# A change to a kernel

A Trainium2 kernel in raw Bass. Each change is traced through the code before it is run; then its result is given, and at the end why.

## The inputs

From the reference program:

~~~python
D_MODEL = 1024
BATCH = 1
SEQ = 512
DEPTH = 2
N_A_LAYERS = DEPTH // 2
N_B_LAYERS = DEPTH - N_A_LAYERS
D_SSM = D_MODEL
SSM_GROUP = 16
N_GROUPS = D_SSM // SSM_GROUP
STATE = 64
N_HEADS = 16
HEAD_DIM = 64
D_ATT = N_HEADS * HEAD_DIM
D_FF = 2816
CONV_W = 3
Q_BLOCK = 128
EPS = 1e-6
DT_MIN = 1e-3
DT_MAX = 1e-1
CTX_LEN = 256
GRID_W = 64
ROPE_BASE = 10000.0
GQA_HEADS = 8
GQA_KV_HEADS = 2
GQA_HEAD_DIM = 64
MLA_HEADS = 8
MLA_Q_RANK = 256
MLA_KV_RANK = 128
MLA_NOPE_DIM = 64
MLA_ROPE_DIM = 32
MLA_V_DIM = 64
ATTN_WIDTH = GQA_HEADS * GQA_HEAD_DIM + MLA_HEADS * MLA_V_DIM
ATTN_SPLITS = (GQA_HEADS * GQA_HEAD_DIM, GQA_KV_HEADS * GQA_HEAD_DIM, GQA_KV_HEADS * GQA_HEAD_DIM,
               MLA_Q_RANK, MLA_KV_RANK, MLA_ROPE_DIM, ATTN_WIDTH)
ATTN_IN = (GQA_HEADS + 2 * GQA_KV_HEADS) * GQA_HEAD_DIM + MLA_Q_RANK + MLA_KV_RANK + MLA_ROPE_DIM + ATTN_WIDTH
HY_WIDTH = D_MODEL
HY_ORDER = 2
HY_SHORT = 3
HY_BANDS = 16
HY_EMB = 1 + 2 * HY_BANDS
HY_FFN = 64
def setup_inputs(seed=0):
    out = dict(first_inputs(seed))
    for name, value in second_inputs(seed + 1).items():
        if name != "x":
            out[name + "_2"] = value
    return out
def setup_inputs(seed=0):
    import zlib
    import numpy as np
    out = dict(_drawn_inputs(seed))
    spreads = {}
    factors = {'norm_mix': 5.403,
     'norm_ffn': 2.794,
     'norm_kv': 5.363,
     'norm_final': 2.871,
     'ssm_a_re': 8.0,
     'ssm_b_re': 3.208,
     'ssm_b_im': 3.172,
     'ssm_c_re': 3.218,
     'ssm_c_im': 3.164,
     'ffn_conv_b': 8.0,
     'ctx_2': 3.129,
     'ada_b_2': 4.483,
     'norm_w_2': 4.952,
     'attn_q_norm_2': 8.0,
     'attn_k_norm_2': 8.0,
     'mla_q_norm_2': 8.0,
     'mla_kv_norm_2': 8.0,
     'hy_conv_b_2': 21.495,
     'hy_ffn_b1_2': 4.393,
     'hy_ffn_b2_2': 3.472,
     'hy_freq_2': 8.0}
    for name, (base, spread) in spreads.items():
        noise = np.random.default_rng([zlib.crc32(name.encode()), seed]).standard_normal(out[name].shape)
        drawn = base * np.exp(spread * noise) if base else spread * noise
        out[name] = __import__('jax').numpy.asarray(drawn.astype(out[name].dtype))
    for name, factor in factors.items():
        out[name] = (out[name] * factor).astype(out[name].dtype)
    return out
~~~

## The kernel

This version passes the check below. Parts that the changes do not touch are left out, as marked.

~~~python
from contextlib import ExitStack
import numpy as np
import concourse.bass as bass
from concourse import mybir
ALU = mybir.AluOpType
ACT = mybir.ActivationFunctionType
AX = mybir.AxisListType
F32 = mybir.dt.float32
F32R = mybir.dt.float32r
P = 128
D = 1024
KT = D // P
L = 512
LC = 256
LA = LC + L
F = 2816
FT = F // P
# ... lines 18 to 27 left out
HALVES = 2 * FT + 3 * KT
# ... lines 29 to 38 left out
for _name, _w in (("mix0", 8), ("mix1", 8), ("ffn0", 8), ("ffn1", 8), ("kv", 8), ("final", 8), ("nw0", 8),
# ... lines 40 to 46 left out
def build(nc, A, out):
    ctx = ExitStack()
    with ctx:
# ... lines 50 to 57 left out
        rms = sb("rms", L)
# ... lines 59 to 62 left out
        with nc.sbuf_tensor("Hb", [P, KT * L], F32) as Hb, nc.sbuf_tensor("ring", [P, SLOTS * PANEL], F32) as ring, \
                nc.sbuf_tensor("big", [P, BIG], F32) as big:
            pass
        with nc.sbuf_tensor("h_hi", [P, KT * L], F32R) as h_hi, nc.sbuf_tensor("raw", [P, 4 * HALF], F32) as raw, \
                nc.sbuf_tensor("h_lo", [P, KT * L], F32R) as h_lo, nc.sbuf_tensor("f_hi", [P, FT * L], F32R) as f_hi, \
                nc.sbuf_tensor("f_lo", [P, FT * L], F32R) as f_lo, nc.sbuf_tensor("w_hi", [P, 2 * HALF], F32R) as w_hi, \
# ... lines 69 to 86 left out
        S = {n: sem(n) for n in (
            "consts_in", "x_in0", "x_in1", "x_in2", "x_in3", "ssm_in", "sq_ready", "sq_used", "h_ready", "x_ready",
# ... lines 89 to 97 left out
            "neg_ready", "lat_hi", "lat_lo", "g_hi", "g_lo", "z_hi", "z_lo", "sp_hi", "sp_lo", "k_zeroed", "k_alone0", "k_alone1",
# ... lines 99 to 102 left out
            "zs_ready", "z_ready", "gate2", "out_done", "ctx_in", "dft_in", "result_out", "kpe_ready", "qkv_ready",
# ... lines 104 to 146 left out
        def w_parts(n):
            w, q = half_width[n], n % 2
            if HALVES_AT["lat"] <= n < HALVES_AT["wo2"]:
                return f_lo[:, 8192 + HALF * q:8192 + HALF * q + w], w_hi[:, HALF * q:HALF * q + w]
            if HALVES_AT["wo2"] <= n < HALVES_AT["hy"]:
                at = (4096 + HALF * q, (6144, 0)[q])
            else:
                return [v[:, HALF * q:HALF * q + w] for v in (w_hi, w_lo)]
            return [f_hi[:, a:a + w] for a in at]
        def half_panel(pe, src, kts):
            n = len(half_read)
            half_width.append(kts * P)
            after = raw_after[n % 4] if n - half_first[0] < 4 else [(S["w_lo"], n - 3)]
            loads.append([src, raw[:, (n % 4) * HALF:(n % 4) * HALF + kts * P], raw_full[n % 4], after])
            pe.wait_ge(S["w_lo"], n + 1)
            return [w.rearrange("p (k n) -> p k n", k=kts) for w in w_parts(n)]
        def enter_halves(gate):
            half_first[0] = len(half_read)
            half_gate[half_first[0]] = gate
            for i in range(4):
                raw_after[i] = occupant[i // 2]
        def leave_halves(h_read):
            n = len(half_read)
            occupant[0] = occupant[1] = [(S["w_lo"], n)]
# ... lines 171 to 177 stand in the diff
        def split_buf(name, k):
            return sq[:, (2 + k % 2) * L:(3 + k % 2) * L] if name == "nw1" else scr[:, (k % 4) * L:(k % 4 + 1) * L]
        NW1_ROWS = ((0, 1, 2), (3, 4, 5), (6, 7))
        SPLIT_AT = {n: KT * i for i, n in enumerate(("ffn0", "kv", "mix1", "ffn1", "nw1"))}
        FACTOR_LATER = ("ffn0", "kv", "ffn1")
        def sm_scale(n):
            return (HD ** -0.5) if n < 32 else 96 ** -0.5
        GATED_AT = (32, 34, 36, 38, 48, 56, 64)
        def sm_head(n):
            return 2 * (n // 8) + n % 2, (n // 2) % 4
        def values_read(n):
            p_ = n // 2
            return full(("o2", p_ // 2)) if p_ % 2 else (S["o2_part"], p_ // 2 + 1)
        block = ctx.enter_context(nc.Block())
        def bigv(at, w):
            return big[:, at:at + w]
        P1, P2, XS, CAO = 0, 8192, 16384, 20544
        BA = bigv(P1, 8192).rearrange("p (r g m) -> p r g m", r=2, g=GH)
# ... lines 196 to 217 left out
        HHI, HLO = (h[:, :].rearrange("p (k t) -> p k t", k=KT) for h in (h_hi, h_lo))
# ... lines 219 to 221 left out
        H_PARTS = {"ffn0": (LATE_HI, LATE_LO), "kv": (LATE_HI, LATE_LO), "mix1": (HHI, HLO), "ffn1": (HHI, HLO),
                   "nw1": (HHI, HLO), "wo2": (HHI, HLO),
# ... lines 224 to 270 left out
        HA = bigv(0, KT * LA).rearrange("p (k t) -> p k t", k=KT)
        XC = Hb[:, 0:KT * LC].rearrange("p (k t) -> p k t", k=KT)
        LAT_HI = [f_hi[:, 6144 + k * L:6144 + (k + 1) * L] for k in range(KT)]
        LAT_LO = [v[:, at:at + L] for v, at in [(f_hi, 10240), (f_hi, 10752)] + [(f_lo, k * L) for k in range(5)] +
# ... lines 275 to 280 left out
        QA = Hb[:, 2048:4096].rearrange("p (k t) -> p k t", k=4)
# ... lines 282 to 329 left out
        def norm_src(name):
            if name == "ctx":
                return [XC[:, k, :] for k in range(KT)], LC, "ones", D
            if name[:2] == "q_":
                return [QA[:, int(name[2]), :]], L, "blk", HD
            if name == "kc":
                return [KA2[:, 0:LC]], LC, "blk", HD
            if name == "kl":
                return [KA2[:, LC:LA]], L, "blk", HD
            if name == "cq":
                return [CQ[:, k, :] for k in range(2)], L, "ones", 2 * P
            if name == "cc":
                return [CKV[:, 0:LC]], LC, "ones", P
            if name == "cl":
                return [CKV[:, LC:LA]], L, "ones", P
            return [X[:, k, :] for k in range(KT)], L, "ones", D
        R_RELEASE = {"final": ("x_normed", 8), "nw0": ("lat_scaled", 8), "ctx": ("ctx_ready", 8),
                     "final2": ("out_done", 8)}
        WIDE_NORMS = ("mix0", "ffn0", "kv", "ffn1", "ctx", "nw0", "nw1", "final2")
        SUMMED = {"ffn0": 8, "kv": 16, "ffn1": 24, "nw0": 40, "nw1": 58, "final2": 66}
        def sq_of(name, k):
            if name in ("mix0", "ffn0", "ffn1"):
# ... lines 352 to 355 left out
                return sq[:, 0:L] if k == 0 else sq[:, (2 + k % 2) * L:(3 + k % 2) * L]
            slot = 1 + (k - 1) % 3 if k else 0
            if name == "nw1":
                return bigv(L * (2 + slot), L)
            return sq[:, slot * L:(slot + 1) * L]
        def squares_kept(name):
            return {"ffn0": KT, "ffn1": KT, "nw0": 2}.get(name, 3)
        SUM_COLS = ffn_buf[:, 0:32 * (KT + 2)].rearrange("p (k n) -> p k n", k=KT + 2)
        WEIGHTED = sq[:, L:2 * L]
        def rows_of(name):
            if name == "final":
                return rows_of("nw0")
            i, n = WIDE_NORMS.index(name), norm_src(name)[1]
            if name == "ctx":
                return scr[0:n // 4, 3 * L:3 * L + P]
            return rms[0:n // 4, (i % 2) * P:(i % 2 + 1) * P]
        def sq_sums(name, k):
            n = 0
            for other in SUMMED:
# ... lines 375 to 381 stand in the diff
            nh = [0]
            def keep_clock(n, bank=None):
                b = turn[0] % 8 if bank is None else bank
                if n and last_release[b]:
                    pe.wait_ge(*last_release[b])
                for _ in range(n):
                    pe.matmul(psum[:, b, 0:256], mat("ident"), mats[:, 0:256], start=True, stop=True)
            def sum_product(o, w, v, first, last):
                for j in range(4):
                    i = pe.matmul(o[32 * j:32 * j + 32, 0:P], w, v[:, j * P:(j + 1) * P], start=first, stop=last,
                                  skip_group_check=True)
                return i
            def sums_before(name):
                o = take(pe, ("norm", name))
                pe.wait_ge(S["sq_sum"], sq_sums(name, KT - 2))
                ones = SUM_COLS[:, KT, :] if name == "nw0" else mat("ones")[:, 0:32]
                sum_product(o, ones, sq_of(name, 0), True, False)
                if name == "nw0":
                    sum_product(o, SUM_COLS[:, KT + 1, :], WEIGHTED, False, False)
            def sums_last(name):
# ... lines 402 to 404 left out
                fills(sum_product(ps(("norm", name)), w, sq_of(name, KT - 1), False, True), ("norm", name))
            def factor(name):
                def mid(t):
# ... lines 408 to 410 left out
                    if t == 1:
# ... lines 412 to 415 left out
                        spread(name)
                return mid
            def norm(name):
                src, n, m, _ = norm_src(name)
                o = take(pe, ("norm", name))
                for k in range(len(src)):
                    pe.wait_ge(S["sq_ready"], n_sq[0] + 1)
                    n_sq[0] += 1
                    if name in WIDE_NORMS:
                        for j in range(n // P):
                            i = pe.matmul(o[32 * j:32 * j + 32, 0:P], mat("ones")[:, 0:32],
                                          sq_of(name, k)[:, j * P:(j + 1) * P], start=k == 0, stop=k == len(src) - 1, skip_group_check=True)
                    else:
                        i = pe.matmul(o[:, 0:n], mat(m), sq[:, (k % 4) * L:(k % 4) * L + n], start=k == 0,
                                      stop=k == len(src) - 1)
                    if k < len(src) - 1 and name != "ctx":
                        i.then_inc(S["sq_used"], 1)
                fills(i, ("norm", name))
                if name in WIDE_NORMS and name not in ("mix0", "ctx", "nw1"):
                    spread(name)
            def spread(name):
                key, r, n = ("rb", name), R_RELEASE.get(name), norm_src(name)[1]
                keep_clock(3 if name == "final2" else 0)
                o = take(pe, key, release=r and (S[r[0]], r[1]))
                pe.wait_ge(S["rn_ready"], WIDE_NORMS.index("nw0" if name == "final" else name) + 1)
                for j in range(n // P):
                    at = 32 * j + 16 * (name == "nw0")
                    pick = mat("ident")[0:n // 4, at:at + 1].broadcast_to([n // 4, P])
                    i = pe.matmul(o[:, j * P:(j + 1) * P], pick, rows_of(name), start=True, stop=True)
                fills(i, key)
            def x_release(base, m):
                return None if base is None else (S["x_ready"], base + m + 1)
            def lin(name, w, nb, src, kts=KT, wait=None, n=L, ms=2, x_base=None, beside=None):
                for p_ in range(nb):
                    s, wp = panel(pe, w[p_][:, :], kts)
                    for m in range(ms):
                        key = (name, ms * p_ + m)
                        o = take(pe, key, release=x_release(x_base, ms * p_ + m))
                        for k in range(kts):
                            if wait and p_ == 0 and m == 0:
                                wait(k)
                            i = pe.matmul(o[:, 0:n], wp[:, k, m * P:(m + 1) * P], src(k), start=k == 0,
                                          stop=k == kts - 1)
                        fills(i, key)
                        if beside:
                            beside(ms * p_ + m)
                    panel_done(s, full(key))
            def h_wait(k):
                pe.wait_ge(S["h_ready"], nh[0] + k + 1)
            for nb in range(4):
                s, wp = panel(pe, A["ssm_w_in"][nb][:, :], KT)
                for jt in range(2):
                    key = ("u", nb, jt)
                    o = take(pe, key, bank=(2 + 2 * nb + jt) % 4)
                    for jj in range(2):
                        for k in range(KT):
                            if nb == 0 and jt == 0 and jj == 0:
                                h_wait(k)
# ... lines 474 to 477 left out
                    if nb == 0 and jt == 0:
                        pe.wait_ge(S["consts_in"], 16)
                        norm("mix0")
# ... lines 481 to 485 left out
            nh[0] += 8
# ... lines 487 to 566 left out
            def lin_split(key_of, w, tiles, hi_wait, lo_wait, beside=None, x_base=None, h=(HHI, HLO), mid=None):
                h_of, l_of = [(lambda k, v=v: v[k] if isinstance(v, list) else v[:, k, :]) for v in h]
                for t in range(tiles):
                    key = key_of(t)
                    o = take(pe, key, release=x_release(x_base, t))
                    hi, lo = half_panel(pe, w[t][:, :], KT)
                    for k in range(KT):
                        if t == 0:
                            hi_wait(k)
                        pe.matmul(o, hi[:, k, :], h_of(k), start=k == 0, stop=False)
                        pe.matmul(o, lo[:, k, :], h_of(k), start=False, stop=False)
                    if mid:
                        mid(t)
                    for k in range(KT):
                        if t == 0:
                            lo_wait(k)
                        i = pe.matmul(o, hi[:, k, :], l_of(k), start=False, stop=k == KT - 1)
                    fills(i, key)
                    half_read.append(full(key))
                    if beside:
                        beside(t)
# ... lines 588 to 592 left out
            lin_split(lambda t: ("glu", t), A["ssm_w_glu"], 16, lambda k: pe.wait_ge(S["yt_hi"], k + 1),
# ... lines 594 to 601 left out
            def ffn(l):
                def beside(t):
                    if t % 2 and 1 <= t // 2 <= ADA_UP:
                        ada_turn(ADA_UP1 * l + t // 2 - 1)
                lin_split(lambda t: (f"up{l}", t), A[f"ffn_w_up{l}"], 2 * FT, h_hi_wait(f"ffn{l}"), h_lo_wait(f"ffn{l}"), beside,
                          h=H_PARTS[f"ffn{l}"], mid=factor(f"ffn{l}"))
                for m in range(KT):
                    key = (f"down{l}", m)
                    o = take(pe, key, release=x_release(8 + 16 * l, m))
                    for kc in range(3):
                        kn = min(KT, FT - KT * kc)
                        hi, lo = half_panel(pe, A[f"ffn_w_down{l}"][m][:, kc * HALF:kc * HALF + kn * P], kn)
                        for k in range(kn):
                            kk = KT * kc + k
# ... lines 616 to 620 left out
                        if kc < 2:
                            i.then_inc(S["w_read"], 1)
                            half_read.append((S["w_read"], 16 * l + 2 * m + kc + 1))
# ... lines 624 to 628 left out
                    if m == 3 and l:
                        norm("ctx")
                    if m == 5 and l:
                        spread("ctx")
            ffn(0)
            lin_split(lambda t: ("k", t), A["kv_k"], 8, h_hi_wait("kv"), h_lo_wait("kv"), h=H_PARTS["kv"],
                      mid=factor("kv"), beside=lambda t: ada_turn(ADA_UP + 7) if t == 1 else None)
            for c in range(2):
                tiles = [take(pe, ("v", c, t)) for t in range(4)]
                for q in range(4):
                    hi, lo = half_panel(pe, A["kv_v"][4 * c + q][:, :], KT)
# ... lines 640 to 653 left out
            lin_split(lambda t: ("q", t), A["attn_w_q"], 8, h_hi_wait("mix1"), h_lo_wait("mix1"),
# ... lines 655 to 737 left out
            lin_split(lambda t: ("wo", t), A["attn_w_o"], 8, o_wait, o_wait, x_base=16, h=(LATE_HI, LATE_LO))
# ... lines 739 to 742 left out
            kv_s, kvp = panel(pe, A["in_kv"][0][:, :], KT)
            ckv_s, ckvp = panel(pe, A["in_ckv"][0][:, :], KT, width=192)
            lat = lambda k: HA[:, k, LC:LA]
            ctx_k = lambda k: XC[:, k, :]
            def keys(what, seg, src, n):
                wp, c0, c1, r0 = {"ka": (kvp, 0, P, 0), "ckv": (ckvp, 0, P, 0), "kpe": (ckvp, P, 192, 64)}[what]
                o = take(pe, (what, seg))
                for k in range(KT):
                    i = pe.matmul(o[r0:r0 + c1 - c0, 0:n], wp[:, k, c0:c1], src(k), start=k == 0, stop=k == KT - 1)
                fills(i, (what, seg))
            def token_values(seg, src, n):
                o = take(pe, ("va", seg))
                for t_ in range(n // P):
                    for k in range(KT):
                        i = pe.matmul(o[:, t_ * P:(t_ + 1) * P], src(k)[:, t_ * P:(t_ + 1) * P], kvp[:, k, P:2 * P],
                                      start=k == 0, stop=k == KT - 1)
                fills(i, ("va", seg))
            pe.wait_ge(S["ctx_ready"], 8)
            sums_before("nw0")
            keys("ka", 0, ctx_k, LC)
            sums_last("nw0")
# ... lines 764 to 774 stand in the diff
            lat_hi, lat_lo = (lambda k: pe.wait_ge(S["lat_hi"], k + 1)), (lambda k: pe.wait_ge(S["lat_lo"], k + 1))
            lin_split(lambda t: ("cq", t), A["in_cq"], 2, lat_hi, lat_lo, beside=lambda m: norm(SMALL_NORMS[2]) if m else None,
                      h=(LAT_HI, LAT_LO))
            keys("kpe", 0, ctx_k, LC)
            keys("ckv", 1, lat, L)
# ... lines 780 to 787 stand in the diff
            for t in (4, 0, 1, 2, 3):
                key = ("rot", t)
                o = take(pe, key, bank=t)
                fills(pe.matmul(o, mat("rope"), QA[:, t, :] if t < 4 else KA2[:, LC:LA], start=True, stop=True), key)
            s, wp = panel(pe, A["mla_w_uq"][0][:, :], 2, width=1024)
            def queries(key, c, bank):
                o = take(pe, key, bank=bank)
                for k in range(2):
                    i = pe.matmul(o, wp[:, k, c * P:(c + 1) * P], CQ[:, k, :], start=k == 0, stop=k == 1)
                fills(i, key)
            for t in range(4):
                queries(("qm", t), t, bank=(5, 6, 7, 0)[t])
            for g in range(2):
                queries(("qpe", g), 4 + g, bank=(5, 7)[g])
                queries(("qturn", g), 6 + g, bank=(6, 4)[g])
            panel_done(s, full(("qturn", 1)))
            s, wp = panel(pe, A["mla_w_ukv"][0][:, :], 1, width=1024)
            for t in range(4):
                for seg, (a, b) in enumerate(((0, LC), (LC, LA))):
# ... lines 807 to 893 left out
            lin_split(lambda t: ("wo2", t), A["attn_w_out"], 8, lambda k: pe.wait_ge(S["g_hi"], k + 1),
                      lambda k: pe.wait_ge(S["g_lo"], k + 1), beside=hidden, x_base=32, h=H_PARTS["wo2"])
            leave_halves(full(("wo2", 7)))
# ... lines 897 to 920 left out
            spread("nw1")
# ... lines 922 to 991 left out
            lin_split(lambda t: (f"z{t // 8}" if t < 24 else "zg", t % 8), A["hy_in"], 32, h_hi_wait("nw1"), h_lo_wait("nw1"),
                      beside=convolve)
            lin_split(lambda t: ("wo3", t), A["hy_w_out"], 8, lambda k: pe.wait_ge(S["z_hi"], k + 1),
# ... lines 995 to 998 left out
            spread("final2")
        @block.sync
        def _(sp):
            def put(dst, src, s):
                sp.dma_start(dst, src).then_inc(S[s], 16)
            put(SM[:, 0:3, :], A["ssm_a"][:, :, :], "ssm_in")
            put(cols[:, :], A["cols"][:, :], "cols_in")
            for i in range(2):
                put(X[:, 2 * i:2 * i + 2, :], A["x"][:, 2 * i:2 * i + 2, :], f"x_in{i}")
            for n, (src, dst, landed, after) in enumerate(loads):
                if n == 1:
                    for i in range(2, 4):
                        put(X[:, 2 * i:2 * i + 2, :], A["x"][:, 2 * i:2 * i + 2, :], f"x_in{i}")
                    put(BRAW[:, :, :, :], A["ssm_b"][:, :, :, :], "bc_in")
                    put(CC[:, :, :, :], A["ssm_c"][:, :, :, :], "bc_in")
                    put(mats[:, :], A["mats"][:, :], "consts_in")
# ... lines 1015 to 1026 left out
        def _(act):
# ... lines 1028 to 1034 left out
            def norm(name, ready=None, then=None, mid=None):
                src, n, _, d = norm_src(name)
                if name in WIDE_NORMS:
                    act.preload_act_table_set("sqrt_and_others")
                if name in WIDE_NORMS[2:]:
                    act.wait_ge(*full(("rb", WIDE_NORMS[WIDE_NORMS.index(name) - 2])))
                for k, s in enumerate(src):
                    if ready:
                        ready(k)
                    if k >= 4:
                        act.wait_ge(S["sq_used"], n_used[0] + k - 3)
                    act.activation(sq[:, (k % 4) * L:(k % 4) * L + n], s, ACT.Square).then_inc(S["sq_ready"], 1)
                n_used[0] += len(src) - 1
                if then is not None:
                    split_hi(then)
                if mid is not None:
                    split_hi(mid)
                act.wait_ge(*full(("norm", name)))
                if name in WIDE_NORMS:
                    dst = rows_of(name)
                    o = ps(("norm", name))[0:n // 4, 0:P]
                else:
                    dst, o = rms[:, 0:n], ps(("norm", name))[:, 0:n]
                frees(act.activation(dst, o, ACT.Sqrt, bias=eps[0:o.shape[0], :], scale=1.0 / d), ("norm", name))
                if then is not None:
                    split_hi(then + 1)
# ... lines 1061 to 1063 left out
            def evac(key, dst, src=None, func=ACT.Copy, **kw):
                act.wait_ge(*full(key))
                frees(act.activation(dst, ps(key) if src is None else src, func, **kw), key)
            def split_hi(n):
                act.wait_ge(raw_full[n % 4], 16 * (n // 4 + 1))
                for w in half_gate.get(n, []):
                    act.wait_ge(*w)
                if n >= 2:
                    act.wait_ge(*half_read[n - 2])
                w = half_width[n]
                act.activation(w_parts(n)[0], raw[:, (n % 4) * HALF:(n % 4) * HALF + w], ACT.Copy).then_inc(S["w_hi"], 1)
# ... lines 1075 to 1087 left out
            def root(name):
                if name not in ("nw0", "nw1", "final2"):
                    act.preload_act_table_set("sqrt_and_others")
                act.wait_ge(*full(("norm", name)))
                frees(act.activation(rows_of(name), ps(("norm", name))[:, 0:P], ACT.Sqrt,
                                     bias=col("eps") if name == "nw0" else eps, scale=1.0 / D), ("norm", name))
# ... lines 1094 to 1098 left out
            def context_root():
                act.wait_ge(*full(("norm", "ctx")))
                frees(act.activation(rows_of("ctx"), ps(("norm", "ctx"))[0:LC // 4, 0:P], ACT.Sqrt,
                                     bias=eps[0:LC // 4, :], scale=1.0 / D), ("norm", "ctx"))
# ... lines 1103 to 1118 left out
            act.wait_ge(*full(("norm", "mix0")))
            frees(act.activation(rows_of("mix0"), ps(("norm", "mix0"))[:, 0:P], ACT.Sqrt, bias=eps, scale=1.0 / D),
                  ("norm", "mix0"))
# ... lines 1122 to 1138 left out
            for t in range(8):
                evac(("U", t), U[:, 8 * t:8 * t + 8, :].rearrange("p g c -> p (g c)"))
            for t in range(16):
                r, g = t // 8, (t % 8) * 4
                evac(("bt", t), BT[:, r, g:g + 4, :].rearrange("p g m -> p (g m)"), scale=1.0 - 2.0 * r)
# ... lines 1144 to 1150 left out
            for t in range(8):
                evac(("K", t), KA[0:32, 4 * t:4 * t + 4, :].rearrange("p g m -> p (g m)"), src=ps(("K", t))[0:32, :])
# ... lines 1153 to 1161 left out
            split_hi(0)
            split_hi(1)
# ... lines 1164 to 1168 left out
            for m in range(8):
                split_hi(2 * m + 2)
                if m < 7:
                    split_hi(2 * m + 3)
                if m >= 2:
                    act.wait_ge(*free(("glu", 2 * (m - 2))))
                evac(("glu", 2 * m + 1), scr[:, (m % 2) * L:(m % 2 + 1) * L], func=ACT.Sigmoid)
                if m == 7:
                    split_hi(2 * m + 3)
                if m:
                    row("ffn0", m - 1)
            row("ffn0", 7)
            def ffn(l):
                n0 = HALVES_AT[f"ffn{l}"]
                root(f"ffn{l}")
                split_hi(n0 + 2)
                split_hi(n0 + 3)
# ... lines 1186 to 1193 left out
                for m in range(FT):
# ... lines 1195 to 1204 left out
                    if m < FT - 1:
                        split_hi(n0 + 2 * m + 4)
                        split_hi(n0 + 2 * m + 5)
# ... lines 1208 to 1210 left out
                for n in range(n0 + 2 * FT + 2, n0 + HALVES):
                    split_hi(n)
# ... lines 1213 to 1215 left out
                    if (n - n0 - 2 * FT) % 3 == 2 and m:
                        if l == 0:
                            row("kv", m - 1)
                        elif m == 3:
# ... lines 1220 to 1222 left out
                        elif m > 3:
# ... lines 1224 to 1231 left out
            split_hi(HALVES_AT["k"])
            row("kv", 7)
            split_hi(HALVES_AT["k"] + 1)
            root("kv")
            for t in range(8):
                split_hi(HALVES_AT["k"] + t + 2)
# ... lines 1238 to 1241 left out
            for q in range(8):
                split_hi(HALVES_AT["v"] + q + 2)
            for t in range(8):
                split_hi(HALVES_AT["q"] + t + 2)
# ... lines 1246 to 1275 left out
            for t in range(6):
                split_hi(HALVES_AT["wo"] + t + 2)
                if t:
                    row("ffn1", t - 1)
            split_hi(HALVES_AT["ffn1"])
            row("ffn1", 5)
            row("ffn1", 6)
            split_hi(HALVES_AT["ffn1"] + 1)
            row("ffn1", 7)
            ffn(1)
            row("nw0", 7)
            root("nw0")
            for k in range(KT):
                act.wait_ge(S["lat_scaled"], k + 1)
                act.activation(HA[:, k, LC:LA], HA[:, k, LC:LA], ACT.Identity, bias=ada[:, 2 * k:2 * k + 1]) \
                    .then_inc(S["h_ready"], 1)
            evac(("ka", 0), KA2[:, 0:LC], src=ps(("ka", 0))[:, 0:LC])
            evac(("ckv", 0), CKV[:, 0:LC], src=ps(("ckv", 0))[:, 0:LC])
            evac(("va", 0), VA[:, 0:2, :].rearrange("p s n -> p (s n)"), src=ps(("va", 0))[:, 0:LC])
            def lat_parts(ks):
# ... lines 1296 to 1313 stand in the diff
                    act.activation(sq[:, k * L:k * L + n], s, ACT.Square).then_inc(S["sq_ready"], 1)
                n_used[0] += len(src) - 1
            def small_root(i):
# ... lines 1317 to 1323 stand in the diff
            small_squares(0)
            evac(("ka", 1), KA2[:, LC:LA])
            small_root(0)
            small_squares(1)
            evac(("va", 1), VA[:, 2:6, :].rearrange("p s n -> p (s n)"))
            small_root(1)
            small_squares(2)
            for t in range(2):
                split_hi(n_lat + 2 + t)
                evac(("cq", t), CQ[:, t, :])
            small_root(2)
            small_squares(3)
            evac(("kpe", 0), KPE[64:128, 0:LC], src=ps(("kpe", 0))[64:128, 0:LC])
            evac(("ckv", 1), CKV[:, LC:LA])
# ... lines 1338 to 1351 stand in the diff
                step(act.activation(first, ps(key)[0:64, 0:n], ACT.Copy))
                own()
                frees(act.activation(second, ps(key)[64:128, 0:n], ACT.Copy), key)
            for t in range(4):
                two_heads(("qm", t), QM[0:64, 2 * t, :], QM[0:64, 2 * t + 1, :], L)
            for t in range(4):
                for seg, (a, b) in enumerate(((0, LC), (LC, LA))):
                    two_heads(("km", t, seg), KM[0:64, 2 * t, a:b], KM[0:64, 2 * t + 1, a:b], b - a)
            for t in range(6):
                evac(("vm", t), VM[:, t, :])
            def sm_exp(n):
                act.wait_ge(S["neg_max"], n + 1)
                if n >= 3:
                    act.wait_ge(*full(("pt", n - 3, 1)))
                frees(act.activation(PR[n % 3].rearrange("p (a k) -> p a k", a=2), ps(("s", n), 2)[:, :, 0:384],
                                     ACT.Exp, bias=small[:, 576 + n % 4:577 + n % 4], scale=sm_scale(n),
                                     accum_out=small[:, 580 + n % 4:581 + n % 4]), ("s", n))
            def sm_evac(n):
                if n >= 4:
                    act.wait_ge(*values_read(n - 4))
                for c in range(1 + (n % 2 == 0)):
                    evac(("pt", n, c), PT[n % 4][:, 3 * c:3 * c + 3, :],
# ... lines 1374 to 1381 left out
            for n in range(64 + 2):
# ... lines 1383 to 1388 left out
                if n in (45, 47):
                    split_hi(HALVES_AT["wo2"] + (n - 45) // 2)
# ... lines 1391 to 1394 left out
            for t in range(6):
                split_hi(HALVES_AT["wo2"] + t + 2)
# ... lines 1397 to 1406 left out
            def spectrum_odd(u, f):
                act.wait_ge(S["spec_used"], 2 * u + f)
                for a in (1, 3):
                    evac(("fs", u, f, a), scr[:, (a // 2) * 512:(a // 2) * 512 + 512])
            n0 = HALVES_AT["hy"]
            for u in range(4):
                if u == 3:
                    split_hi(n0)
                    split_hi(n0 + 1)
# ... lines 1416 to 1428 left out
            def z_turn(o_, hf):
                if 2 * o_ + hf:
                    act.wait_ge(*full(("sp", 4 * o_ + 2 * hf - 1, 3)))
                for t in range(4):
                    evac(("zt", o_, hf, t), ZT[:, t, :])
            def z_odd(u):
# ... lines 1435 to 1438 left out
                for a, i in ((1, 0), (3, 1)):
                    evac(("sp", u, a), OCS[:, i, :])
# ... lines 1441 to 1448 left out
            for n in range(32):
                w, t = n // 8, n % 8
                split_hi(n0 + n + 2)
# ... lines 1452 to 1456 left out
                else:
# ... lines 1458 to 1463 left out
                    evac(("zg", t), SILU_G[t % 2], func=ACT.Silu)
# ... lines 1465 to 1471 left out
            for t in range(6):
                split_hi(HALVES_AT["wo3"] + t + 2)
# ... lines 1474 to 1480 left out
        def _(pool):
# ... lines 1482 to 1502 left out
            for hf in range(2):
                pool.dma_start(scr[16 * hf:16 * hf + 16, 0:GH], A["ssm_d"][:, hf * GH:(hf + 1) * GH]).then_inc(S["d_in"], 16)
# ... lines 1505 to 1528 left out
            def ada_load(j):
# ... lines 1530 to 1533 left out
                pool.dma_start(ada_weights(j), A[f"ada_w{j // 24}"][j % 24][:, :].rearrange("p (k n) -> p k n", k=KT)) \
# ... lines 1535 to 1537 left out
            for n in range(HALVES):
                split_lo(HALVES_AT["ffn0"] + n)
                if n in ADA_ISSUE[0]:
                    ada_load(ADA_ISSUE[0][n])
            split_lo(HALVES_AT["k"])
            split_lo(HALVES_AT["k"] + 1)
            def other_half(sig, h, dst, src):
                pool.dma_start(dst[half(h + 1), :], src[half(h), :]).then_inc(S[sig], 16)
            for t in range(9):
                if t < 8:
                    split_lo(HALVES_AT["k"] + t + 2)
# ... lines 1549 to 1559 left out
            for q in range(7):
                split_lo(HALVES_AT["v"] + q + 2)
# ... lines 1562 to 1564 left out
            for t in range(9):
                if t < 8:
                    split_lo(HALVES_AT["q"] + t + 1)
# ... lines 1568 to 1579 left out
            for n in range(HALVES_AT["wo"] + 1, HALVES_AT["ffn1"]):
                split_lo(n)
            for n in range(HALVES):
                split_lo(HALVES_AT["ffn1"] + n)
                if n in ADA_ISSUE[1]:
                    ada_load(ADA_ISSUE[1][n])
                if n == 2 * FT + 5:
                    pool.wait_ge(*full(("up1", 2 * FT - 1)))
                    pool.dma_start(XC[:, :, :], A["ctx"][:, :, :]).then_inc(S["ctx_in"], 16)
            pool.wait_ge(S["x_ready"], 32)
            pool.wait_ge(*full(("norm", "nw0")))
            pool.dma_start(ROPE[:, :, :], A["rope"][:, :, :]).then_inc(S["rope_in"], 16)
            for n in range(HALVES_AT["lat"], HALVES_AT["wo2"]):
# ... lines 1593 to 1612 left out
            pool.dma_start(small[0:64, 0:128], A["hy_w12"][:, :]).then_inc(S["hid_in"], 16)
            pool.dma_start(EMB[0:33, :], A["emb"][:, :]).then_inc(S["hid_in"], 16)
            pool.memset(HID[1][64:65, :], 1.0).then_inc(S["hid_one"], 1)
            pool.wait_ge(S["hid_one"], 1)
            for i in range(2):
                split_lo(HALVES_AT["wo2"] + i)
            pool.wait_ge(*full(("o2", 15)))
            pool.dma_start(W3[0:65, :], A["hy_w3"][:, :]).then_inc(S["w3_in"], 16)
            pool.dma_start(DEC[:, :, :], A["decay"][:, :, :]).then_inc(S["dec_in"], 16)
            for t in range(6):
                split_lo(HALVES_AT["wo2"] + t + 2)
            for t in range(8):
                pool.wait_ge(*full(("wo2", t)))
            pool.dma_start(DFT[:, :], A["dft"][:, :]).then_inc(S["dft_in"], 16)
            for u in range(4):
                if u == 3:
                    split_lo(HALVES_AT["hy"])
                    split_lo(HALVES_AT["hy"] + 1)
# ... lines 1631 to 1642 left out
            for n in range(HALVES_AT["hy"] + 2, HALVES_AT["end"]):
                split_lo(n)
        @block.vector
        def _(dve):
# ... lines 1647 to 1653 left out
            def inv_rms(name):
                _, n, _, _ = norm_src(name)
                dve.wait_ge(*free(("norm", name)))
# ... lines 1657 to 1665 left out
            def norm(name, gain, dst, shift=None, sig="h_ready"):
                src, n, _, _ = norm_src(name)
                r = inv_rms(name)
                for k, s in enumerate(src):
                    if shift is None:
                        STT(dst(k), s, gain(k), r, ALU.mult, ALU.mult).then_inc(S[sig], 1)
                    else:
                        step(STT(dst(k), s, gain(k), r, ALU.mult, ALU.mult))
                        if k:
                            dve.wait_ge(S["dve_step"], steps[0] - 1)
                            TS(dst(k - 1), dst(k - 1), shift(k - 1), None, ALU.add).then_inc(S[sig], 1)
                if shift is not None:
                    own()
                    TS(dst(k), dst(k), shift(k), None, ALU.add).then_inc(S[sig], 1)
# ... lines 1680 to 1709 left out
            for k in range(KT):
                dve.wait_ge(S[f"x_in{k // 2}"], 16)
                TS(H[:, k, :].rearrange("p (t m) -> p t m", t=4), X[:, k, :].rearrange("p (m t) -> p t m", t=4),
                   col("mix0", k), None, ALU.mult).then_inc(S["h_ready"], 1)
# ... lines 1714 to 1764 left out
            dve.wait_ge(*free(("norm", "mix0")))
# ... lines 1766 to 1838 left out
            for m in range(8):
                a_, b_ = ("glu", 2 * m), ("glu", 2 * m + 1)
# ... lines 1841 to 1846 left out
                if m:
                    rest("ffn0", m - 1)
                if m > 1:
                    add_square("ffn0", m - 1)
            rest("ffn0", 7)
            def add_x(name, gatecol=None, beside=None, factor=None, then=None, squares=None):
                for m in range(8):
                    if beside:
                        beside(m)
# ... lines 1856 to 1865 left out
                    elif gatecol is None:
# ... lines 1867 to 1903 left out
            def ada_finish():
# ... lines 1905 to 1919 left out
                fv = cols[:, COLS["final"]:COLS["final"] + 8]
# ... lines 1921 to 1952 left out
            def ffn(l):
# ... lines 1954 to 1986 left out
                def beside(m):
# ... lines 1988 to 1991 left out
                def finish(m):
# ... lines 1993 to 1996 left out
                    if m == 5:
                        dve.wait_ge(*free(("norm", "ctx")))
# ... lines 1999 to 2008 left out
                add_x(f"down{l}", beside=finish if l else beside, factor=8 + 16 * l, then=None if l else "kv")
# ... lines 2010 to 2077 left out
            add_x("wo", then="ffn1")
            ffn(1)
            dve.wait_ge(*free(("norm", "nw0")))
# ... lines 2081 to 2085 left out
            dve.wait_ge(*full(("rb", "final")))
            for k in range(KT):
                STT(X[:, k, :], X[:, k, :], col("final", k), ps(("rb", "final")), ALU.mult, ALU.mult) \
                    .then_inc(S["x_normed"], 1)
            for k in range(KT):
                dve.wait_ge(S["lat_hi"], k + 1)
                TT(LAT_LO[k], HA[:, k, LC:LA], LAT_HI[k].bitcast(F32), ALU.subtract).then_inc(S["lat_lo"], 1)
            outs = {"kc": [KA2[:, 0:LC]], "kl": [KA2[:, LC:LA]], "cq": [CQ[:, 0, :], CQ[:, 1, :]], "cc": [CKV[:, 0:LC]],
                    "cl": [CKV[:, LC:LA]]}
            gains = {"q": "qn", "kc": "kn", "kl": "kn", "cq": "mq", "cc": "mkv", "cl": "mkv"}
            for name in SMALL_NORMS:
                o = [QA[:, int(name[2]), :]] if name[0:2] == "q_" else outs[name]
                gname = "qn" if name[0:2] == "q_" else gains[name]
                norm(name, lambda k: col(gname, k), lambda k: o[k], sig="qkv_ready")
            dve.wait_ge(S["qkv_ready"], len(SMALL_NORMS) + 1)
            dve.wait_ge(S["rope_in"], 16)
            for t in (4, 0, 1, 2, 3):
                key = ("rot", t)
                q = QA[:, t, :] if t < 4 else KA2[:, LC:LA]
# ... lines 2105 to 2112 left out
                for a in range(2):
                    rr = slice(64 * a, 64 * a + 64)
                    v, hi, lo, sig = (QA[rr, t, :], QS[rr, 2 * t + a, :], Q_REST[rr, t, :], "q_split") if t < 4 else \
# ... lines 2116 to 2220 left out
            add_x("wo2", lambda m: adac(0, 2, m), beside=hidden, squares="nw1")
# ... lines 2222 to 2234 left out
            def decay(u):
# ... lines 2236 to 2242 left out
                for d, t in FILTERS:
# ... lines 2244 to 2246 left out
                    if (u, d, t) == (0, 1, 0):
                        dve.wait_ge(*free(("norm", "nw1")))
# ... lines 2249 to 2374 left out
            norm("final2", lambda k: col("final2", k), lambda k: X[:, k, :], sig="out_done")
def _panels(w, width=256):
    r, c = w.shape
    return w.reshape(r // P, P, c // width, width).transpose(2, 1, 0, 3).reshape(c // width, P, r // P * width)
# ... lines 2379 to 2430 left out
def layouts(i):
# ... lines 2432 to 2436 left out
        v = v.reshape(2, GH, ST, -1)
        return v.transpose(0, 2, 1, 3).reshape(P, GH, -1)
    dt = np.repeat(g("ssm_log_dt")[0][:, None], ST, axis=1)
    a["ssm_a"] = np.stack([ssm(g("ssm_a_re")[0])[:, :, 0], ssm(g("ssm_a_im")[0])[:, :, 0], ssm(dt)[:, :, 0]], axis=1)
    a["ssm_b"] = np.stack([ssm(g("ssm_b_re")[0]), ssm(g("ssm_b_im")[0])], axis=1)
    a["ssm_c"] = np.stack([ssm(g(n)[0].transpose(0, 2, 1)) for n in ("ssm_c_re", "ssm_c_im")], axis=1)
    a["ssm_d"] = g("ssm_d")[0].T
    a["ssm_w_in"] = _panels(g("ssm_w_in")[0])
    def paired(w, width=256):
        r, c = w.shape
        return _panels(w.reshape(r, 2, c // 256, P).transpose(0, 2, 1, 3).reshape(r, c), width)
    a["ssm_w_glu"] = paired(g("ssm_w_glu")[0], P)
    for l in range(2):
        a[f"ffn_w_up{l}"] = paired(g("ffn_w_up")[l], P)
        a[f"ffn_w_down{l}"] = _panels(g("ffn_w_down")[l], P)
        a[f"ada_w{l}"] = _panels(g("ada_w_2")[l], P)
    a["kv_k"] = _panels(g("kv_w")[:, :D], P)
    a["kv_v"] = g("kv_w")[:, D:].reshape(4, 2, P, 2, 512).transpose(3, 0, 2, 1, 4).reshape(8, P, HALF)
    a["attn_w_q"] = _panels(g("attn_w_q")[0], P)
# ... lines 2456 to 2462 stand in the diff
    a["in_ckv"] = _panels(np.concatenate([win[:, 1024:1184], win[:, 1152:1184][:, partner]], axis=1), 192)
    order = np.concatenate([heads, np.arange(512, 1024)])
    a["in_gate"] = _panels(win[:, 1184:][:, order], P)
    a["attn_w_out"] = _panels(g("attn_w_out_2")[0][order], P)
    uq = g("mla_w_uq_2")[0].reshape(2 * P, 8, 96)
    a["mla_w_uq"] = _panels(np.concatenate([v.reshape(2 * P, -1) for v in (uq[:, :, :64], uq[:, :, 64:],
                                                                           uq[:, :, 64:][:, :, partner])], axis=1), 1024)
    ukv = g("mla_w_ukv_2")[0].reshape(P, 8, 2, 64).transpose(0, 2, 1, 3).reshape(P, 1024)
    a["mla_w_ukv"] = _panels(ukv, 1024)
    a["hy_in"] = _panels(g("hy_w_in_2")[0], P)
    a["hy_w_out"] = _panels(g("hy_w_out_2")[0], P)
    w12 = np.zeros((64, 128), np.float32)
    w12[0:33, 0:64] = g("hy_ffn_w1_2")[0]
    w12[:, 64:128] = g("hy_ffn_w2_2")[0]
    a["hy_w12"] = w12
    a["hy_w3"] = np.concatenate([g("hy_ffn_w3_2")[0], g("hy_ffn_b3_2")[0][None]], axis=0)
    fw = np.zeros((P, 3), np.float32)
    for q, n in enumerate(("hy_freq_2", "hy_ffn_b1_2", "hy_ffn_b2_2")):
        fw[0:64, q] = g(n)[0]
    two = lambda v: np.concatenate([v, v])[:, None]
    parts = {
        "mix0": _fm(g("norm_mix")[0]), "mix1": _fm(g("norm_mix")[1]), "ffn0": _fm(g("norm_ffn")[0]),
        "ffn1": _fm(g("norm_ffn")[1]), "kv": _fm(g("norm_kv")), "final": _fm(g("norm_final")),
# ... lines 2486 to 2508 left out
~~~

## The check

Each version is built for the chip and then run in the instruction-level simulator with its race detector on. The run must end, and the outputs must be finite and agree with the reference within bounds. A version can fail by a data race, a semaphore race, a deadlock, NaN or inf, wrong values, a read of memory that it has not written, or a refusal by the build. The simulator fills memory that was never written with NaN and refuses most reads of bytes that still belong to an earlier tile.

## Change 1, to the kernel above

~~~diff
--- before.py
+++ after.py
@@ -171,7 +171,7 @@
             occupant[2] = occupant[3] = [h_read]
             ring_turn[0] = 0
         HALVES_AT, n_ = {}, 0
-        for name_, count_ in (("glu", 16), ("ffn0", HALVES), ("k", 8), ("v", 8), ("q", 8), ("wo", 8), ("ffn1", HALVES), ("lat", 10), ("wo2", 8),
+        for name_, count_ in (("glu", 16), ("ffn0", HALVES), ("k", 8), ("v", 8), ("q", 8), ("wo", 8), ("ffn1", HALVES), ("lat", 14), ("wo2", 8),
                               ("hy", 32), ("wo3", 8), ("end", 0)):
             HALVES_AT[name_] = n_
             n_ += count_
@@ -375,7 +375,7 @@
                 if other == name:
                     return n + (2 * k + 1 if name == "nw0" else k)
                 n += 13 if other == "nw0" else 6
-        SMALL_NORMS = ("q_0", "q_1", "q_2", "q_3", "kc", "kl", "cq", "cc", "cl")
+        SMALL_NORMS = ("kc", "kl", "cc", "cq", "cl", "q_0", "q_1", "q_2", "q_3")
         @block.tensor
         def _(pe):
             n_sq = [0]
@@ -764,11 +764,12 @@
             keys("ckv", 0, ctx_k, LC)
             spread("nw0")
             token_values(0, ctx_k, LC)
-            lin("qa", A["in_q"], 2, lat, wait=h_wait, beside=lambda m: spread("final") if m == 1 else None)
             enter_halves([full(("down1", 7))])
-            nh[0] += 8
+            for t in range(KT):
+                pe.wait_ge(S["h_ready"], KT + t + 1)
             keys("ka", 1, lat, L)
             norm(SMALL_NORMS[0])
+            spread("final")
             token_values(1, lat, L)
             norm(SMALL_NORMS[1])
             panel_done(kv_s, full(("va", 1)))
@@ -780,8 +781,10 @@
             norm(SMALL_NORMS[3])
             keys("kpe", 1, lat, L)
             panel_done(ckv_s, full(("kpe", 1)))
+            lin_split(lambda t: ("qa", t), A["in_q"], 4, lat_hi, lat_lo,
+                      beside=lambda m: norm(SMALL_NORMS[4 + m // 2]) if m % 2 == 0 else None, h=(LAT_HI, LAT_LO))
             lin_split(lambda t: ("gate", t), A["in_gate"], 8, lat_hi, lat_lo,
-                      beside=lambda m: norm(SMALL_NORMS[4 + m]) if m < 5 else None, h=(LAT_HI, LAT_LO))
+                      beside=lambda m: norm(SMALL_NORMS[6 + m]) if m < 3 else None, h=(LAT_HI, LAT_LO))
             leave_halves(full(("gate", 7)))
             slots_used[0] = 2
             pe.wait_ge(S["qkv_ready"], len(SMALL_NORMS) + 1)
@@ -1296,18 +1299,15 @@
                 for k in ks:
                     act.wait_ge(S["h_ready"], 8 + k + 1)
                     act.activation(LAT_HI[k], HA[:, k, LC:LA], ACT.Copy).then_inc(S["lat_hi"], 1)
+            n_lat = HALVES_AT["lat"]
             lat_parts(range(4))
-            for t in range(4):
-                evac(("qa", t), QA[:, t, :])
-                if t < 2:
-                    lat_parts((2 * t + 4, 2 * t + 5))
-            n_lat = HALVES_AT["lat"]
             split_hi(n_lat)
+            lat_parts(range(4, KT))
             split_hi(n_lat + 1)
             def small_squares(i):
                 name = SMALL_NORMS[i]
                 src, n, _, _ = norm_src(name)
-                src0 = {"q_": ("qa", 3), "kc": ("ka", 0), "kl": ("ka", 1), "cq": ("cq", 1), "cc": ("ckv", 0),
+                src0 = {"q_": ("qa", int(name[2]) if name[:2] == "q_" else 0), "kc": ("ka", 0), "kl": ("ka", 1), "cq": ("cq", 1), "cc": ("ckv", 0),
                         "cl": ("ckv", 1)}[name if name[:2] != "q_" else "q_"]
                 act.wait_ge(*free(src0))
                 for k, s in enumerate(src):
@@ -1317,7 +1317,7 @@
                 name = SMALL_NORMS[i]
                 _, n, _, d = norm_src(name)
                 if i:
-                    act.wait_ge(S["qkv_ready"], i + (i > 6))
+                    act.wait_ge(S["qkv_ready"], i + (i > 3))
                 act.wait_ge(*full(("norm", name)))
                 frees(act.activation(rms[:, 0:n], ps(("norm", name))[:, 0:n], ACT.Sqrt, bias=eps, scale=1.0 / d),
                       ("norm", name))
@@ -1338,14 +1338,19 @@
             small_root(3)
             small_squares(4)
             evac(("kpe", 1), KPE[64:128, LC:LA], src=ps(("kpe", 1))[64:128, :])
+            for t in range(4):
+                split_hi(n_lat + 4 + t)
+                evac(("qa", t), QA[:, t, :])
+                if t % 2 == 0:
+                    small_root(4 + t // 2)
+                    small_squares(5 + t // 2)
             for i in range(8):
-                if i < 5:
-                    split_hi(n_lat + 4 + i)
-                    small_root(4 + i)
-                    if i < 4:
-                        small_squares(5 + i)
-                elif i == 5:
-                    split_hi(n_lat + 9)
+                if i < 6:
+                    split_hi(n_lat + 8 + i)
+                if i < 3:
+                    small_root(6 + i)
+                    if i < 2:
+                        small_squares(7 + i)
                 evac(("gate", i), G2[:, i, :], func=ACT.Silu)
             def two_heads(key, first, second, n):
                 act.wait_ge(*full(key))
@@ -2456,7 +2461,7 @@
     a["attn_w_o"] = _panels(g("attn_w_o")[0], P)
     win = g("attn_w_in_2")[0]
     heads = np.arange(512).reshape(2, 4, 64).transpose(1, 0, 2).reshape(-1)
-    a["in_q"] = _panels(win[:, heads])
+    a["in_q"] = _panels(win[:, heads], P)
     a["in_kv"] = _panels(win[:, 512:768])
     a["in_cq"] = _panels(win[:, 768:1024], P)
     partner = np.arange(32) ^ 8
~~~

### Trace

1. Hunks in order.
 - The `lat` count goes from 10 to 14, so later `HALVES_AT` values rise by 4.
 - `SMALL_NORMS` becomes kc, kl, cc, cq, cl, q_0..q_3.
 - PE drops `lin("qa")` and `nh[0] += 8`, waits on `h_ready` 9..16 explicitly, and moves `spread("final")` to after `norm(SMALL_NORMS[0])`.
 - PE gains a `lin_split` of 4 qa tiles before the gate, and the beside norms are renumbered.
 - ACT: lat_parts order, `src0` for q norms, the `qkv_ready` threshold `i > 3`, and new qa and gate loops.
 - The host lays out `in_q` in 128-wide panels.

2. Do the halves add up? PE consumes 2 (cq) + 4 (qa) + 8 (gate) = 14. ACT splits n_lat and n_lat+1, then n_lat+2..3 in the cq loop, n_lat+4..7 in the qa loop, and n_lat+8..13 under `if i < 6`. That is 14 as well. `split_hi(n)` waits for `half_read[n - 2]`: n_lat+4 waits for full qa 0, whose weights are halves n_lat+2 and its successors already issued. The gate's n_lat+8 waits for full gate 0, which uses half n_lat+8-2. Each wait points backwards. A shift of 4 keeps both `n % 4` and `n % 2` for wo2 and hy, so raw slots and half buffers keep their parity. The Pool loop runs over the `HALVES_AT` range; its body is left out.

3. Are the loaded shapes consistent? `half_panel` takes A["in_q"][t] as KT*128 = 1024 columns, and `_panels(..., P)` gives 4 panels of that width. qa tile t is heads columns 128t..128t+127, the same tile as `ms * p_ + m` produced before. The product uses hi and lo parts as the gate does. The values agree.

4. Is `h_ready` counted correctly? The first DVE loop gives 8, and ACT's `HA` loop gives 8 more. The old `h_wait(k)` used nh[0]=8, so 9..16; the new loop has `KT + t + 1`, the same numbers. ACT increments them before anything that needs ka 1, and `lat_parts` follows on the same engine with its own wait.

5. `qkv_ready` thresholds: kc, kl and cc give 1 each and cq gives 2. Root 3 waits for 3, which is kc, kl, cc. Root 4 waits for 4+1 = 5, cq included. Root 8 waits for 9. The total is 10 = len + 1, matching the unchanged waits.

6. Does each norm meet its squares?
 - Squares 2 (cc) waits for ckv 0 freed, which happened earlier. Squares 3 (cq) comes after both cq evacuations. Squares 4 (cl) comes after ckv 1.
 - PE runs norm 4 beside qa 0. ACT evacuates qa 0, runs root 4, then squares 5 (q_0, freed qa 0).
 - PE runs norm 5 beside qa 2. ACT then runs root 5 and squares 6 (q_1, freed).
 - PE norms 6, 7, 8 sit beside gate 0, 1, 2, with roots 6..8 and squares 7, 8 on ACT.
 No wait cycle shows.

7. Next, the moved `spread("final")`. Which bytes does it read? `rows_of("final")` returns `rows_of("nw0")`. nw0 has index 5 in `WIDE_NORMS`, so i % 2 = 1, and with n = 512 the operand is `rms[0:128, 128:256]`. Its PE matmuls read that four times, once per j.

8. Who writes `rms` next? ACT's `small_root(0)`: `act.activation(rms[:, 0:n], ...)`. SMALL_NORMS[0] is now kc with n = LC = 256, so the write covers `rms[:, 0:256]`, including columns 128..255. The ranges overlap in all partitions.

9. What orders the two? `small_root(0)` skips `if i:` and waits only on `full(("norm", "kc"))`. That increment rides on the last matmul of `norm(SMALL_NORMS[0])`. In the old PE order the final spread was issued during qa, before `norm(q_0)`; the TensorE page says matmuls complete in program order, so the old full implied that the spread had read. Now the PE order is ka 1, norm kc, spread final, so the full of norm kc fires before the spread's matmuls.

10. Could another ACT wait close it? Before small_root(0), ACT waits on h_ready, the raw and half gates, free ka 0 and full ka 1. All of these precede the spread on PE or come from elsewhere. None names `("rb", "final")`. DVE does wait on full rb final, so its own rewriting of rms for kc is safe, and root 1 is behind `qkv_ready` 1 and is safe too. Only root 0 is open. PE's side waits on `rn_ready` at the nw0 count and on a bank, rotating to the one after norm kc; neither depends on or holds back ACT's Sqrt.

11. Could a deadlock come first? norm kc needs squares 0, which need ka 0 freed and the early splits. These need nothing from DVE's final pass. The spread is then issued and DVE continues. The run reaches the conflict.

12. Weighing: counts, panels and norm pairing hold. The ACT write of `rms[:, 0:256]` against the PE read of `rms[0:128, 128:256]` is unordered on every schedule. If ACT won, the final scale would also be wrong, but the detector should meet the race first. The forecast is a data race on `rms` between `small_root(0)` and `spread("final")`.

Verdict before the run: it fails with a data race (chance of passing: 4 in 100).

### Result

The version failed with a data race.

~~~text
RaceCondition: Single-core race (core 0)
WRITE(rms) without proper synchronization with prior op READ(rms) which is PE instruction #5900, but this WRITE is only synchronized with PE instructions through #5896.
Prior Instruction I-6878 :  PE Matmult out=[dt.float32@psum_set+896:[[4096, 128], [1, 128]]] in=[dt.float32@rms_set+128:[[512, 128], [1, 128]], dt.float32@mats_set+96:[[896, 128], [0, 128]]] start_tensor_calc=True stop_tensor_calc=True tile_size=(128, 128) tile_position=(0, 0)  update:S[bank_full1]++1
Current Instruction I-13002 : ACT Activation wait:S[bank_full0]>=46 out=[dt.float32@rms_set:[[512, 128], [1, 256]]] in=[dt.float32@psum_set:[[4096, 128], [1, 256]], dt.float32@small_set+639:[[640, 128], [1, 1]], 0.015625, 0] func=ActivationFunctionType.Sqrt  update:S[bank_free0]++1
~~~

## Trying a fix

Steps 7 to 10 already found this fault. The message's READ is PE #5900, `rms` columns 128 to 255; the WRITE is the Sqrt over columns 0 to 255, ordered only through #5896. Before `small_root(0)` writes, ACT needs `full(("rb", "final"))`; this keeps the moved spread where it is.

~~~diff
--- before.py
+++ after.py
@@ -1319,4 +1319,6 @@
                 if i:
                     act.wait_ge(S["qkv_ready"], i + (i > 3))
+                else:
+                    act.wait_ge(*full(("rb", "final")))
                 act.wait_ge(*full(("norm", name)))
                 frees(act.activation(rms[:, 0:n], ps(("norm", name))[:, 0:n], ACT.Sqrt, bias=eps, scale=1.0 / d),
~~~

The new wait covers the last of the spread's four matmuls, so all reads of `rms` precede the Sqrt. The spread does not depend on that Sqrt, so no cycle appears, and later increments of the same bank's semaphore follow in PE order. Later roots stay behind `qkv_ready`. The remaining risk is a second fault in the reordered part: the buffers behind `enter_halves` without the old qa panels, or memory shared with `QA`, whose placement rests on left-out lines. Chance of passing: 72 in 100.

The patched version passed the check.

The passing run confirms that the wait on `full(("rb", "final"))` orders the reported pair in the simulator; the patched version was not run on a chip. The patch cures the fault and keeps the spread's new place. It gives up the freedom of ScalarE's first small root, and of what is queued behind it, to run before the final spread. Issuing `spread("final")` ahead of `norm(SMALL_NORMS[0])` on TensorE is another place to mend.

## Why change 1 failed

The deciding rule is on the Trainium skill's PSUM page: matmuls start and complete in program order, so the completion count of one matmul covers those issued before it and none issued after it. In the kernel before the change, the spread ran beside qa tile 1, ahead of the first small norm, so that norm's full covered its reads.

A chip is exposed too. The Trainium skill's architecture overview calls unsynchronised concurrent access to the same memory a real hazard, and an early Sqrt would replace the root rows that scale `X`.

The trace in hindsight. Steps 7 to 10 decided it, and they hold: the shared columns, the missing wait at `i` = 0, and the full that fires before the spread.

Step 2 has one slip: qa 0 reads the one half `n_lat+2`, not its successors as well. The wait of `split_hi(n_lat + 4)` on full qa 0 still points backwards.

Recounted and right: 14 halves, `h_ready` 9 to 16, `qkv_ready` thresholds 3, 5 and 9 with a total of 10, and nw0 at index 5.

Step 10's claims about how the bank is taken, and about DVE rewriting `rms` for kc, rest on left-out lines. So does step 2's Pool loop body.

The patched version keeps the qa split, the new norm order and the thresholds. Its pass settles the halves and pairing doubts of steps 2 to 6 for the simulator, and with them the forecast's doubt about the buffers. Step 11 is borne out by the failing run itself, which reached the conflict.

To carry over. When a compute instruction that reads a shared buffer is moved on its engine's queue, find the next writer of those bytes and check that some wait ahead of that write, directly or through another engine, needs the completion increment of the moved read, of a later compute instruction on that engine or of a drain behind the read. Look first at the first trip of a loop whose wait sits under `if i:`.
